# A change to a kernel

A Trainium2 kernel in raw Bass. Each change is traced through the code before it is run; then its result is given, and at the end why.

## The inputs

From the reference program:

~~~python
D_MODEL = 1024
BATCH = 1
SEQ = 256
DEPTH = 2
N_MIXERS = 3
D_PLE = 256
NORM_EPS = 1e-6
Q_BLOCK = 128
NEG_INF = -1e30
MLA_HEADS = 16
MLA_Q_RANK = 384
MLA_KV_RANK = 256
MLA_NOPE = 64
MLA_ROPE = 32
MLA_V = 64
ROPE_THETA = 10000.0
DIL_PATTERNS = ((128, 1), (512, 4), (2048, 16))
DIL_GROUPS = len(DIL_PATTERNS)
DIL_HEADS = 16
DIL_HEAD_DIM = 64
REL_BUCKETS = 32
REL_MAX_DIST = 2048
FOX_HEADS = 16
FOX_HEAD_DIM = 64
D_FF = -(-8 * D_MODEL // (3 * 256)) * 256
HEAD_DIM = 64
N_MIX_HEADS = D_MODEL // HEAD_DIM
CONV_WIDTH = D_MODEL // 4
CONV_GROUPS = CONV_WIDTH // HEAD_DIM
RET_HEADS = (N_MIX_HEADS - CONV_GROUPS) // 2
MOBA_HEADS = N_MIX_HEADS - CONV_GROUPS - RET_HEADS
RET_WIDTH = RET_HEADS * HEAD_DIM
MOBA_WIDTH = MOBA_HEADS * HEAD_DIM
IN_COLS = 4 * RET_WIDTH + 3 * MOBA_WIDTH + 3 * CONV_WIDTH
CONV_K = 3
RET_CHUNK = 128
MOBA_BLOCK = 256
MOBA_TOPK = 3
MOBA_Q_CHUNK = 16
REL_MAX_DIST_2 = 128
ROPE_BASE = 10000.0
DN_ALPHA = (2.0 * DEPTH) ** 0.25
def setup_inputs(seed=0):
    out = dict(first_inputs(seed))
    for name, value in second_inputs(seed + 1).items():
        if name != "x":
            out[name + "_2"] = value
    return out
def setup_inputs(seed=0):
    import zlib
    import numpy as np
    out = dict(_drawn_inputs(seed))
    spreads = {}
    factors = {'rel_bias_2': 4.709}
    for name, (base, spread) in spreads.items():
        noise = np.random.default_rng([zlib.crc32(name.encode()), seed]).standard_normal(out[name].shape)
        drawn = base * np.exp(spread * noise) if base else spread * noise
        out[name] = jnp.asarray(drawn.astype(out[name].dtype))
    for name, factor in factors.items():
        out[name] = (out[name] * factor).astype(out[name].dtype)
    return out
~~~

## The kernel

This version passes the check below. Parts that the changes do not touch are left out, as marked.

~~~python
from contextlib import ExitStack, contextmanager
import math
import numpy as np
import concourse.bass as bass
from concourse import mybir
F32 = mybir.dt.float32
F32R = mybir.dt.float32r
I32 = mybir.dt.int32
BF16 = mybir.dt.bfloat16
ALU = mybir.AluOpType
ACT = mybir.ActivationFunctionType
AX = mybir.AxisListType
P = 128
SEQ = 256
TB = SEQ // P
# ... lines 16 to 24 left out
HOLD = 3
LANES = 3
MLA_Q, MLA_KV, NOPE, ROPE, MLA_V = 384, 256, 64, 32, 64
MLA_A = MLA_Q + MLA_KV + ROPE
MLA_HD = NOPE + ROPE
MLA_GROUP = 4
MLA_STEPS = 16 // MLA_GROUP
DIL = ((128, 1), (512, 4), (2048, 16))
NG = len(DIL)
PAIRS = 8
HD = 64
RH = 6
RW = RH * HD
BUCKETS = 32
CAUSAL_W = P + 2 * P
SPAN = 3 * P
NEG = -1e30
RMS_EPS, LN_EPS = 1e-6, 1e-5
ALPHA = 4.0 ** 0.25
MLA_WIDTHS = (3 * MLA_GROUP * MLA_HD, 2 * MLA_GROUP * NOPE, 2 * MLA_GROUP * MLA_V)
DIL_WIDTHS = (W, W, W, 3 * 384, 3 * 384, 2 * 384)
PROJ_N, FFN_OUT_N = KT // 2, FT // 2
TAIL1 = PROJ_N + FT + FFN_OUT_N + PROJ_N + 1
TAIL2 = PROJ_N + FT + FFN_OUT_N
MIX2_WIDTHS = (W,) * 9 + (3 * 384, 3 * 384, 2 * 384) + (W,) * 3
STAGES = (
    ("w_mla_a", 1, (W, W, W)),
    ("w_mla_heads", MLA_STEPS, MLA_WIDTHS),
    ("w_tail0", TAIL1 // GROUP, (W,) * GROUP),
    ("w_dil", PAIRS, DIL_WIDTHS),
    ("w_tail1", TAIL1 // GROUP, (W,) * GROUP),
    ("w_mix2", 1, MIX2_WIDTHS),
    ("w_tail2", TAIL2 // GROUP, (W,) * GROUP), ("w_tail2b", 1, (W,) * (TAIL2 % GROUP)),
    ("w_mix3", 1, MIX2_WIDTHS),
    ("w_tail3", TAIL2 // GROUP, (W,) * GROUP), ("w_tail3b", 1, (W,) * (TAIL2 % GROUP)),
)
CHUNKS = sum(n * len(ws) for _, n, ws in STAGES)
C_MLA_A = 0
PIECES = tuple((0, kt * BANK, BANK, kt) for kt in range(4)) + tuple((1, kt * BANK, BANK, kt) for kt in range(4)) + (
    (2, 0, 4 * (MLA_A - BANK), 0), (2, 4 * (MLA_A - BANK), 4 * (MLA_A - BANK), 4))
C_MLA = 3
C_ROWS = C_MLA + 3 + SLOTS
K_FIRST_AT = 1
WARM = 12
C_TAIL0 = C_MLA + MLA_STEPS * 3
C_DIL = C_TAIL0 + TAIL1
C_TAIL1 = C_DIL + PAIRS * 6
C_L2 = C_TAIL1 + TAIL1
C_L3 = C_L2 + len(MIX2_WIDTHS) + TAIL2
FIRST = (C_TAIL0, C_TAIL1, C_L2 + len(MIX2_WIDTHS), C_L3 + len(MIX2_WIDTHS))
C_WO = FIRST
C_IN = tuple(c + PROJ_N for c in FIRST)
C_OUT = tuple(c + FT for c in C_IN)
C_GATE = tuple(c + FFN_OUT_N for c in C_OUT[:2])
C_PROJ = tuple(c + PROJ_N for c in C_GATE)
C_MIX = (C_MLA_A, C_DIL, C_L2, C_L3)
TURN_TILES = (0, 5, 8, 8, 8, 8, 8, 8, 3, 8, 8, 3, 8)
(T_MLA, T_MLA_C, T_FFN0, T_PLE0, T_DIL, T_FFN1, T_PLE1,
 T_MIX2, T_RET2, T_FFN2, T_MIX3, T_RET3, T_FFN3) = range(len(TURN_TILES))
T_FFN = (T_FFN0, T_FFN1, T_FFN2, T_FFN3)
C_PARTS = (range(0, 1), range(1, 3), range(3, 5))
# ... lines 86 to 92 stand in the diff
Y_AT = {("wo", 0): (3, 5), ("wo", 1): (0, 3), ("out", 0): (0, 4), ("out", 1): (0, 4), ("out", 2): (0, 4), ("out", 3): (0, 4)}
PAIRS_AT = ((4, 5), (6, 7), (2, 3))
ROWS_AT = {T_FFN0: ((3, 4), (5, 6)), T_DIL: ((4,), (6,)), T_FFN1: ((0, 1), (3, 6)),
           T_FFN2: ((6, 7), (0, 1)), T_FFN3: ((6, 7), (0, 1))}
TURNED_AT = {t: (1, 3) if t == T_DIL else (2, 3, 0, 1) for t in ROWS_AT}
TWOS = {t: len(at[0]) for t, at in ROWS_AT.items()}
TWOS_BEFORE = {t: sum(TWOS[u] for u in ROWS_AT if u < t) for t in ROWS_AT}
BEGUN = {t: 2 * n for t, n in TWOS.items()}
BEGUN_BEFORE = {t: 2 * n for t, n in TWOS_BEFORE.items()}
D_NEAR, D_FAR = (1, 5), (3, 6)
D_TILE = (0, 1, 0)
PAIRED = tuple(FT - BEGUN[t] for t in T_FFN)
FIRST_OF = {T_FFN0: C_IN[0], T_DIL: C_DIL, T_FFN1: C_IN[1], T_FFN2: C_IN[2], T_FFN3: C_IN[3]}
R_AT = {T_FFN0: 7, T_DIL: 5, T_FFN1: 7}
BIAS_AT = ((7, 0), (7, 32), (7, 64), (7, 96))
GAINED = (T_MLA, T_MLA_C, T_FFN0, T_DIL, T_FFN1)
YS = (("wo", 0), ("out", 0), ("proj", 0), ("wo", 1), ("out", 1), ("proj", 1), ("wo", 2), ("out", 2), ("wo", 3), ("out", 3))
LN_YS = YS[6:]
def turn_at(t):
    return TURN_AT.get(t, (4, 5, 6, 7))
def turn_parts(t, tb):
    for k in range(TURN_HALVES[t]):
        b = tb * TURN_HALVES[t] + k
        yield b, turn_at(t)[b], C_PARTS[k] if t == T_MLA_C else range(4 * k, min(4 * k + 4, TURN_TILES[t]))
def y_at(name, l):
    return Y_AT.get((name, l), (0, 2))
def y_chunk(name, l):
    return {"wo": lambda: C_WO[l] + PROJ_N, "out": lambda: C_OUT[l] + FFN_OUT_N, "proj": lambda: C_PROJ[l] + 1}[name]() - 1
def rows_before(t):
    return 2 * TB * sum(u not in (T_RET2, T_RET3) for u in range(T_FFN0, t))
def rows_of(t, tb, half):
    return rows_before(t) + 2 * tb + half + 1
def build(nc, x, xT, pT, positions, inv_freq, gain_fm, gain_rows, onehot, rel_table, rel_table_2, causal, decay,
          ret_cos, ret_sin, ffn_conv, mix_conv, identity, weights, out):
    heads_all = NG * 16 + RH
    bias_rows = nc.dram_tensor("bias_rows", [heads_all, SPAN], F32, kind="Internal").ap()
    bias_tiles = nc.dram_tensor("bias_tiles", [heads_all, P, 2 * P], F32, kind="Internal").ap()
    ctx = ExitStack()
    with ctx:
        def sb(name, shape, dt=F32, at=ctx):
            return at.enter_context(nc.sbuf_tensor(name, shape, dt))
        def sem(name):
            return ctx.enter_context(nc.semaphore(name))
        with ExitStack() as part:
            raw = sb("raw", [P, SLOTS, W], F32, part)
        w_lo = sb("w_lo", [P, SLOTS, W], F32R)
        w_hi = sb("w_hi", [P, SLOTS, W], F32R)
        h = sb("h", [P, TB, D])
        t1 = sb("t1", [P, TB, D])
        xt_both = sb("xt_both", [P, 2, KT, SEQ], F32R)
        xt_hi, xt_lo = xt_both[:, 0], xt_both[:, 1]
        ot_hi = sb("ot_hi", [P, KT, SEQ], F32R)
        ot_lo = sb("ot_lo", [P, KT, SEQ], F32R)
        p_raw = sb("p_raw", [P, 2, 2, SEQ])
        gbuf = sb("gbuf", [P, 2, D])
        ident = sb("ident", [P, P])
        mask = sb("mask", [P, CAUSAL_W])
        gains = sb("gains", [P, len(GAINED), KT])
        fconv = sb("fconv", [P, 2, FT, 3])
        mconv = sb("mconv", [P, 2, 2, 3])
        rcos = sb("rcos", [P, TB, HD // 2])
# ... lines 154 to 156 left out
        inv_f = sb("inv_f", [P, ROPE // 2])
        cos_p = sb("cos_p", [P, TB, ROPE // 2])
        sin_p = sb("sin_p", [P, TB, ROPE // 2])
# ... lines 160 to 180 left out
        with ExitStack() as part:
            oneh = sb("oneh", [BUCKETS + 1, NG + 1, SPAN], F32, part)
            brow = sb("brow", [96 + RH, NG + 1, SPAN], F32, part)
            ang = sb("ang", [P, 3, TB, ROPE // 2], F32, part)
            a_rows = sb("a_rows", [P, TB, MLA_A], F32, part)
            k_rot = sb("k_rot", [P, TB, ROPE], F32, part)
            rtmp = sb("rtmp", [P, 4, TB, MLA_GROUP, ROPE // 2], F32, part)
# ... lines 188 to 219 left out
        psum = ctx.enter_context(nc.psum_tensor("psum", [P, 8, BANK], F32))
# ... lines 221 to 229 left out
        def table_of(tab, turns, t, kt):
            return tab[:, turns.index(t), kt:kt + 1]
# ... lines 232 to 255 left out
        bias_src_in = sem("bias_src_in")
# ... lines 257 to 286 left out
        ang_ready = sem("ang_ready")
# ... lines 288 to 346 left out
        dve_step = sem("dve_step")
# ... lines 348 to 350 left out
        def _(sp):
# ... lines 352 to 376 left out
            sp.dma_start(oneh[:, :, :], onehot).then_inc(bias_src_in, 16)
            sp.wait_ge(table_set, 1)
            sp.dma_start(table[0:BUCKETS, 0:NG * 16], rel_table).then_inc(bias_src_in, 16)
            sp.dma_start(table[0:BUCKETS, NG * 16:], rel_table_2).then_inc(bias_src_in, 16)
# ... lines 381 to 447 left out
        def _(pe):
# ... lines 449 to 465 left out
            def arrive(t, tb, kt):
                if t == T_MLA_C and kt in (0, 1):
                    pe.wait_ge(xt_ready, BANKS_BEFORE[t] + tb * TURN_HALVES[t] + kt + 1)
                elif t not in (None, T_MLA_C) and kt % 4 == 0:
# ... lines 470 to 489 left out
            def begin_tiles(t, c, then):
                twos = TWOS[t]
                def part(k, views, tb, midway=lambda: None):
                    tok = slice(tb * P, (tb + 1) * P)
                    bank = ROWS_AT[t][tb][k]
                    for half, (hi, lo) in enumerate(views):
                        for j in range(KT // 2):
                            kt = half * KT // 2 + j
                            arrive(t, tb, kt)
                            ins = split_x(psum[:, bank, :], xt_hi[:, kt, tok], xt_lo[:, kt, tok],
# ... lines 500 to 527 left out
            def tiles_product(c, bank):
                hi, lo = chunk(c, 2 * P)
                for half in range(2):
                    f = slice(half * P, (half + 1) * P)
                    for kt in range(KT):
                        ins = split_w(psum[:, bank, half * SEQ:(half + 1) * SEQ], hi[:, kt, f], lo[:, kt, f],
                                      xt_hi[:, kt, :], xt_lo[:, kt, :], kt == 0, kt == KT - 1)
                ins.then_inc(chunk_used, 1)
            def paired_product(c, banks, second=lambda: None):
# ... lines 537 to 544 left out
                for f, both in parts:
                    for kt in range(KT):
                        mm(both[:, 0], lo[:, kt, f], xt_hi[:, kt, :], False, False)
# ... lines 548 to 623 left out
            xt = (xt_hi, xt_lo)
            def ffn(l):
# ... lines 626 to 641 left out
                    wide_chunk(C_OUT[l], m, FFN_OUT_N, (ht_hi, ht_lo), y_at("out", l),
                               second=(lambda: pe.wait_ge(hidden_ready, l * FT + FT - 2)) if m == 0 else lambda: None)
                pe.wait_ge(hidden_ready, l * FT + FT)
                wide_end(C_OUT[l], FFN_OUT_N, (ht_hi, ht_lo), y_at("out", l), (T_PLE0, T_PLE1, T_MIX3, None)[l], l >= 2)
            ot = (ot_hi, ot_lo)
            def wo(l, m):
                wide_chunk(C_WO[l], m, PROJ_N, ot, y_at("wo", l), l >= 2)
            def wo_part(l, m):
                hi, lo = chunk(C_WO[l] + m, D)
                return lambda tb, midway=None: wide_block(tb, m, hi, lo, PROJ_N, ot, y_at("wo", l), False, midway)
            def ple(l, t, then):
                gate_at, proj_at = (0, 2), (4, 6)
                def gate_part(m, hi, lo, tb):
                    arrive(t, tb, 0)
                    arrive(t, tb, 4)
                    return wide_block(tb, m, hi, lo, PROJ_N, xt, gate_at)
                begin(t, range(C_GATE[l], C_GATE[l] + 3), D, gate_part)
                gate3 = chunk(C_GATE[l] + 3, D)
                wide_block(0, 3, *gate3, PROJ_N, xt, gate_at).then_inc(gate0_ready, 1)
                pe.wait_ge(p_ready, l + 1)
                proj = chunk(C_PROJ[l], D)
                wide_block(0, 0, *proj, 1, ot, proj_at).then_inc(y0_ready, 1)
                wide_block(1, 3, *gate3, PROJ_N, xt, gate_at).then_inc(chunk_used, 1)
                turn_block(then, 0)
                wide_block(1, 0, *proj, 1, ot, proj_at).then_inc(chunk_used, 1)
            def a_first(kt):
                pe.wait_ge(x_lo_ready, kt + 1)
                pe.wait_ge(piece_hi, kt + 1)
                c, at, n, _ = PIECES[kt]
                cols, start, stop = slice(at, at + n), kt == 0, kt == KT - 1
                hi, lo = w_hi[:, c, cols], w_lo[:, c, cols]
                for tb in range(TB):
                    tok = slice(tb * P, (tb + 1) * P)
                    mm(psum[:, 2 * tb, :], xt_hi[:, kt, tok], hi, start, False)
                    mm(psum[:, 2 * tb, :], xt_lo[:, kt, tok], hi, False, False)
                pe.wait_ge(piece_lo, kt + 1)
                for tb in range(TB):
                    ins = mm(psum[:, 2 * tb, :], xt_hi[:, kt, tb * P:(tb + 1) * P], lo, False, stop)
                if kt % 4 == 3:
                    ins.then_inc(chunk_used, 1)
            def a_rest():
                n = MLA_A - BANK
                hi, lo = chunk(2, n)
                for tb in range(TB):
                    tok = slice(tb * P, (tb + 1) * P)
                    for kt in range(KT):
                        if tb == 0 and kt % 4 == 0:
                            pe.wait_ge(piece_lo, KT + kt // 4 + 1)
                        ins = split_x(psum[:, 2 * tb + 1, 0:n], xt_hi[:, kt, tok], xt_lo[:, kt, tok], hi[:, kt, :], lo[:, kt, :],
                                      kt == 0, kt == KT - 1)
                    if tb == 0:
                        ins.then_inc(a0_ready, 1)
                ins.then_inc(chunk_used, 1)
            pe.wait_ge(warm_set, 1)
            for _ in range(WARM):
                mm(psum[:, 3, :], warm[:, 0:P], warm, True, True)
            for kt in range(KT):
                a_first(kt)
            a_rest()
            pe.wait_ge(ident_in, 16)
            def bias(g):
                n, (bank, at) = 16 if g < NG else RH, BIAS_AT[g]
# ... lines 704 to 711 stand in the diff
                rows_product(c, gq, range(3), xt, [psum[:, 3, 0:gq], psum[:, 4, 0:gq]], True, True, t)
                if t is not None:
                    pe.wait_ge(xt_ready, BANKS_BEFORE[t] + TURN_BANKS[t])
                kv = (xt_hi[:, 3:5, :], xt_lo[:, 3:5, :])
                rows_product(c + 1, gk, range(2), kv, [psum[:, 5, 0:gk], psum[:, 5, gk:2 * gk]], True, True)
                rows_product(c + 2, gk, range(2), kv, [psum[:, 6, 0:gk], psum[:, 6, gk:2 * gk]], True, True)
            def turn_heads(rows, at):
                for hh in range(MLA_GROUP):
                    for tb in range(TB):
                        bank, off = at + hh // 2, (hh % 2) * SEQ + tb * P
                        ins = nc.tensor.transpose(psum[0:MLA_HD, bank, off:off + P], rows[:, tb, hh, :], ident[:, :])
                return ins
            def mla_turn_first():
                pe.wait_ge(k_roped, 1)
                pe.wait_ge(k_copied, 1)
                turn_heads(k_rows, K_FIRST_AT).then_inc(k_turned, 1)
                pe.wait_ge(roped, 1)
                turn_heads(q_rows, 3).then_inc(q_turned, 1)
                pe.wait_ge(heads_copied, 1)
            def mla_turn(step):
                pe.wait_ge(roped, step + 1)
                turn_heads(q_rows, 3).then_inc(q_turned, 1)
                pe.wait_ge(heads_copied, step + 1)
                turn_heads(k_rows, 5).then_inc(k_turned, 1)
            def mla_scores(step, first=False):
                if not first:
                    pe.wait_ge(over_ready, step)
                pe.wait_ge(q_ready, step + 1)
                pe.wait_ge(k_ready, step + 1)
                for hh in range(MLA_GROUP):
                    ins = mm(psum[:, 0, hh * P:(hh + 1) * P], qT[:, hh, 0:P], kT[:, hh, 0:P], True, True)
                ins.then_inc(scored, 1)
                for hh in range(MLA_GROUP):
                    ins = mm(flat[:, BANK + hh * SEQ:BANK + (hh + 1) * SEQ], qT[:, hh, P:SEQ], kT[:, hh, :], True, True)
                ins.then_inc(scored, 1)
            def spread(bank, off, qb, head0):
                for hh in range(2):
                    rows = slice(64 * hh, 64 * hh + 64)
                    inverse = rinv_q[:, qb, head0 + hh:head0 + hh + 1]
                    ins = mm(psum[rows, bank, off:off + P], inverse.to_broadcast([P, HD]), ident[:, :], True, True)
                return ins
            def mla_probs(step):
                pe.wait_ge(exped, 2 * step + 2)
                for j in range(3 * MLA_GROUP):
                    ins = nc.tensor.transpose(flat[:, j * P:(j + 1) * P], prob0[:, j * P:(j + 1) * P], ident[:, :])
                ins.then_inc(p_turned, 1)
            def mla_sum(step, bank_free):
                pe.wait_ge(pt_ready, step + 1)
                pe.wait_ge(sums_inverted, step + 1)
                for j in range(MLA_GROUP // 2):
                    for qb in range(2):
                        ins = spread(0, j * SEQ + qb * P, qb, 2 * j)
                ins.then_inc(sums_spread, 1)
                pe.wait_ge(heads_copied, step + 1)
                bank_free()
                for hh in range(MLA_GROUP):
                    rows = slice(64 * (hh % 2), 64 * (hh % 2) + 64)
                    off = (hh // 2) * SEQ
                    far = MLA_GROUP + 2 * hh
                    mm(psum[rows, 7, off:off + P], v_rows[:, step % 2, 0, hh, :], probT0[:, hh, :], True, True)
                    mm(psum[rows, 7, off + P:off + SEQ], v_rows[:, step % 2, 0, hh, :], probT0[:, far, :], True, False)
                    ins = mm(psum[rows, 7, off + P:off + SEQ], v_rows[:, step % 2, 1, hh, :], probT0[:, far + 1, :], False, True)
# ... lines 774 to 781 stand in the diff
            mla_probs(0)
            mla_turn(1)
            mla_sum(0, lambda: pe.wait_ge(brow_out, NG + 1))
            for step in range(1, MLA_STEPS - 1):
                mla_scores(step)
                mla_gemm(step + 1)
                mla_probs(step)
                mla_turn(step + 1)
                mla_sum(step, lambda: pe.wait_ge(ot_ready, step))
            last = MLA_STEPS - 1
            mla_scores(last)
            pe.wait_ge(ot_ready, 1)
            wo(0, 0)
            pe.wait_ge(ot_ready, 2)
            wo1 = wo_part(0, 1)
            wo1(0, lambda: mla_probs(last))
            mla_sum(last, lambda: None)
            pe.wait_ge(ot_ready, 3)
            wo2 = wo_part(0, 2)
            wo2(0)
            pe.wait_ge(ot_ready, last + 1)
            wo3 = wo_part(0, 3)
            wo3(0).then_inc(y0_ready, 1)
            wo1(1).then_inc(chunk_used, 1)
            wo2(1).then_inc(chunk_used, 1)
            turn_block(T_FFN0, 0)
            wo3(1).then_inc(chunk_used, 1)
            ffn(0)
            ple(0, T_PLE0, T_DIL)
            def d_tiles(u, pair, turn_last=None):
                if u == 1 and pair > 0:
                    pe.wait_ge(d_maxed, 4 * pair - 2)
                if u == 2 and pair > 0:
                    pe.wait_ge(dqk_copied, NG * pair + 1)
                elif pair > 0:
                    pe.wait_ge(dqk_copied, NG * pair)
                def second():
                    if u == 0 and pair > 1:
                        pe.wait_ge(d_ready, pair - 1)
                    if turn_last is not None:
                        turn_last()
                paired_product(C_DIL + 6 * pair + u, (D_TILE[u], D_TILE[u] + 2), second)
            def d_values(n, pair):
                if n == 0 and pair > 0:
                    pe.wait_ge(d_maxed, 4 * pair - 2)
                    pe.wait_ge(dqk_copied, NG * pair + 2)
                elif n == 0:
                    pe.wait_ge(dqk_copied, BEGUN[T_DIL])
                kts = (range(0, 3), range(3, 6), range(6, 8))[n]
                rows_product(C_DIL + 6 * pair + 3 + n, 3 * P, kts, xt, [psum[:, 3, 0:3 * P], psum[:, 4, 0:3 * P]],
                             n == 0, n == 2)
            def d_near(hh, g):
                return psum[:, D_NEAR[hh], g * P:(g + 1) * P]
            def d_far(hh, g):
                at = D_FAR[hh] * BANK + g * SEQ
                return flat[:, at:at + SEQ]
            def d_scores(pair, par):
                pe.wait_ge(dqk_copied, NG * (pair + 1))
                if pair > 0:
                    pe.wait_ge(d_pt, 2 * pair)
                qk = [dqk[64 * hh:64 * hh + 64, par] for hh in range(2)]
                for g in range(NG):
# ... lines 844 to 889 left out
            def then(turn_last):
                turn_r(2, T_DIL)
                d_tiles(2, 0, turn_last)
            begin_tiles(T_DIL, C_DIL, then)
# ... lines 894 to 915 left out
            turn_block(T_FFN1, 0)
# ... lines 917 to 919 left out
            for l in (2, 3):
# ... lines 921 to 925 left out
                def mix_part(k, hi, lo, tb):
# ... lines 927 to 929 left out
                    for j in range(4):
                        kt = 4 * half + j
                        ins = split_x(mix_bank(b, tb), xt_hi[:, kt, tok], xt_lo[:, kt, tok], hi[:, j, :], lo[:, j, :],
# ... lines 933 to 1014 left out
        def _(act):
# ... lines 1016 to 1025 left out
            def turn_hi_block(t, dst, tb):
                tok = slice(tb * P, (tb + 1) * P)
                for b, at, kts in turn_parts(t, tb):
                    act.wait_ge(turned, BANKS_BEFORE[t] + b + 1)
                    for n, kt in enumerate(kts):
                        src = psum[:, at, n * P:(n + 1) * P]
                        if t in GAINED:
                            ins = nc.scalar.activation(dst[:, kt, tok], src, ACT.Copy, scale=table_of(gains, GAINED, t, kt))
                    if t not in GAINED:
                        ins = nc.scalar.activation(dst[:, kts.start:kts.stop, tok],
                                                   psum[:, at, 0:len(kts) * P].rearrange("p (k t) -> p k t", t=P), ACT.Copy)
                    ins.then_inc(turned_hi, 1)
# ... lines 1038 to 1050 left out
            def border(t, y, c, normed):
                twos = TWOS.get(t, 0)
                for tb in range(TB):
# ... lines 1054 to 1058 left out
                    turn_hi_block(t, xt_hi, tb)
# ... lines 1060 to 1076 left out
            def ffn(l):
# ... lines 1078 to 1094 left out
                if l < 2:
                    act.wait_ge(p_in, 16)
                    nc.scalar.activation(ot_hi[:, 0:2, :], p_raw[:, l], ACT.Copy).then_inc(p_hi_ready, 1)
                else:
                    load_norm(2 * (l - 2) + 1)
                for m in range(1, FFN_OUT_N - 1):
                    ahead(C_OUT[l] + m, LEAD)
                last = C_OUT[l] + FFN_OUT_N - 1
                if l < 2:
                    border((T_PLE0, T_PLE1)[l], ("out", l), last, False)
                elif l == 2:
                    border(T_MIX3, None, last, False)
            def load_norm(count):
                act.wait_ge(rows_ready, rows_of((T_FFN2, T_MIX3, T_FFN3)[count - 1], TB - 1, 1))
                for slot in range(2):
                    load_gain(4 + 2 * count + slot, slot)
            def ple(l, then):
                for m in range(PROJ_N - 1):
                    ahead(C_GATE[l] + m, LEAD)
                for tb in range(TB):
                    if tb == 0:
                        act.wait_ge(gate0_ready, l + 1)
                    else:
                        ahead(C_GATE[l] + PROJ_N - 1, LEAD)
                        act.wait_ge(chunk_used, C_PROJ[l])
                    nc.scalar.activation(t1[:, tb, :], flat[:, 2 * tb * BANK:(2 * tb + 2) * BANK],
                                         ACT.Sigmoid).then_inc(sig_ready, 1)
                border(then, None, C_PROJ[l], then == T_DIL)
            pieces = [0]
            def hi_piece(count=1):
                for k in range(pieces[0], pieces[0] + count):
                    c, at, n, _ = PIECES[k]
                    act.wait_ge(piece_in[k], 16)
                    nc.scalar.activation(w_hi[:, c, at:at + n], raw[:, c, at:at + n], ACT.Copy).then_inc(piece_hi, 1)
                pieces[0] += count
            act.wait_ge(warm_set, 1)
            nc.scalar.activation(preset[:, 4:5], warm[:, 0:1].bitcast(F32), ACT.Copy)
            act.wait_ge(gains_in, 16)
            for kt in range(KT):
                if kt % 2 == 0:
                    act.wait_ge(xT_in[kt // 2], 16)
                nc.scalar.activation(xt_hi[:, kt, :], x_cols[:, kt, :], ACT.Copy,
                                     scale=table_of(gains, GAINED, T_MLA, kt)).then_inc(x_hi_ready, 1)
                hi_piece()
            hi_piece(2)
            for tb in range(TB):
                act.wait_ge(x_in[tb], 16)
                h_squares(tb)
            ahead(C_MLA)
            load_gain(0, 0)
            load_gain(1, 1)
            ahead(C_MLA, 2)
            def a_squares(tb):
                nc.scalar.activation(unused[tb][:, 0:MLA_Q], a_rows[:, tb, 0:MLA_Q], ACT.Square, scale=MLA_Q ** -0.5,
                                     accum_out=stat[:, tb:tb + 1])
                nc.scalar.activation(unused[tb][:, MLA_Q:MLA_Q + MLA_KV], a_rows[:, tb, MLA_Q:MLA_Q + MLA_KV],
                                     ACT.Square, scale=MLA_KV ** -0.5,
                                     accum_out=stat[:, TB + tb:TB + tb + 1]).then_inc(squared, 1)
            act.wait_ge(a0_ready, 1)
            nc.scalar.activation(a_rows[:, 0, :], flat[:, 0:MLA_A], ACT.Copy).then_inc(a0_copied, 1)
            act.wait_ge(ang_ready, 1)
            nc.scalar.activation(sin_p[:, :, :], ang[:, 0], ACT.Sin)
# ... lines 1157 to 1166 stand in the diff
                nc.scalar.activation(brow[at:at + n, g, :], psum[at:at + n, bank, 0:SPAN], ACT.Copy).then_inc(brow_out, 1)
            gq, gk = MLA_GROUP * MLA_HD, MLA_GROUP * NOPE
            def mla_heads(at):
                c = C_MLA + 3 * at
                if at == 0:
                    ahead(c)
                    act.wait_ge(ra_ready, 1)
                elif at == 1:
                    mla_exp(0, 0)
                    ahead(c, 3)
                else:
                    ahead(c, 3)
                    mla_exp(at - 1, 0)
                act.wait_ge(chunk_used, c + 1)
                for tb in range(TB):
                    ins = nc.scalar.activation(q_rows[:, tb, :, :].rearrange("p h d -> p (h d)"), psum[:, 3 + tb, 0:gq],
                                               ACT.Copy, scale=rstd[:, 4 + tb:5 + tb])
                ins.then_inc(q_copied, 1)
                if at > 0:
                    mla_exp(at - 1, 1)
                act.wait_ge(chunk_used, c + 2)
                for tb in range(TB):
                    ins = nc.scalar.activation(k_rows[:, tb, :, 0:NOPE],
                                               psum[:, 5, tb * gk:(tb + 1) * gk].rearrange("p (h d) -> p h d", d=NOPE), ACT.Copy,
                                               scale=rstd[:, 6 + tb:7 + tb])
                if at == 0:
                    ins.then_inc(k_copied, 1)
                act.wait_ge(chunk_used, c + 3)
                if at > 1:
                    act.wait_ge(o_summed, at - 1)
                for tb in range(TB):
                    ins = nc.scalar.activation(v_rows[:, at % 2, tb, :, :].rearrange("p h d -> p (h d)"),
                                               psum[:, 6, tb * gk:(tb + 1) * gk], ACT.Copy, scale=rstd[:, 6 + tb:7 + tb])
                ins.then_inc(heads_copied, 1)
                if at == 0:
                    ahead(c + 1)
            def mla_qT(step):
                act.wait_ge(q_turned, step + 1)
                nc.scalar.activation(qT[:, :, :].rearrange("p h t -> p (h t)"), flat[0:MLA_HD, 3 * BANK:5 * BANK],
                                     ACT.Copy).then_inc(q_ready, 1)
            def mla_exp(step, qb):
                act.wait_ge(maxed, 2 * step + qb + 1)
                for hh in range(MLA_GROUP):
                    part = (slice(hh * P, (hh + 1) * P) if qb == 0
                            else slice(MLA_GROUP * P + hh * SEQ, MLA_GROUP * P + (hh + 1) * SEQ))
                    m = qb * MLA_GROUP + hh
                    ins = nc.scalar.activation(prob0[:, part], prob0[:, part], ACT.Exp, bias=nmax[:, m:m + 1],
                                               accum_out=rsum_q[:, qb, hh:hh + 1])
                ins.then_inc(exped, 1)
            def mla_pT(step):
                act.wait_ge(p_turned, step + 1)
                nc.scalar.activation(probT0[:, :, :].rearrange("p j q -> p (j q)"), flat[:, 0:3 * BANK],
                                     ACT.Copy).then_inc(pt_ready, 1)
            def mla_out(step):
                act.wait_ge(o_scaled, step + 1)
                nc.scalar.activation(ot_hi[:, bass.ds(2 * step, 2), :].rearrange("p j t -> p (j t)"), psum[:, 7, :],
                                     ACT.Copy).then_inc(o_hi, 1)
            mla_heads(0)
            mla_qT(0)
            for g in range(NG + 1):
                bias_copy(g)
            ahead(C_MLA + 2)
# ... lines 1229 to 1254 left out
            border(T_FFN0, ("wo", 0), C_WO[0] + 3, True)
            load_gain(2, 0)
            ffn(0)
            ple(0, T_DIL)
# ... lines 1259 to 1276 left out
            def d_exp(pair, hh):
                for qb, part in enumerate((slice(0, 3 * P), slice(3 * P, 9 * P))):
                    act.wait_ge(d_maxed, 4 * pair + 2 * hh + qb + 1)
                    col = 2 * hh + qb
                    nc.scalar.activation(prob1[:, hh, part], prob1[:, hh, part], ACT.Exp, bias=nmax[:, col:col + 1],
# ... lines 1282 to 1341 left out
            border(T_FFN1, ("wo", 1), C_WO[1] + 3, True)
# ... lines 1343 to 1346 left out
            for l in (2, 3):
# ... lines 1348 to 1384 left out
                for m in range(2 * RH):
                    part = sc2[:, m % RH, near if m < RH else far]
                    ins = nc.scalar.activation(part, part, ACT.Exp, bias=nmax[:, m:m + 1], accum_out=rsum[:, m:m + 1])
# ... lines 1388 to 1404 left out
                for tb in range(TB):
                    turn_hi_block((T_RET2, T_RET3)[n], ot_hi, tb)
# ... lines 1407 to 1411 left out
        def _(dve):
# ... lines 1413 to 1471 left out
            def add_rms_y(y, slot, load, t):
                dve.wait_ge(g_in[slot], 16 * load)
                for tb in range(TB):
# ... lines 1475 to 1492 left out
                    turn_lo_block(t, xt_hi, xt_lo, tb)
# ... lines 1494 to 1556 left out
                if l < 2:
                    dve.wait_ge(p_in, 16)
                    dve.wait_ge(p_hi_ready, l + 1)
                    v.tensor_tensor(ot_lo[:, 0:2, :], p_raw[:, l], ot_hi[:, 0:2, :].bitcast(F32), ALU.subtract).then_inc(p_ready, 1)
            def ple(l, then):
                for tb in range(TB):
                    dve.wait_ge(sig_ready, TB * l + tb + 1)
                    y_ready(("proj", l), tb)
                    rows = flat[:, (4 + 2 * tb) * BANK:(6 + 2 * tb) * BANK]
                    for half in range(2):
                        cols = slice(half * BANK, (half + 1) * BANK)
                        step(v.tensor_tensor(rows[:, cols], rows[:, cols], t1[:, tb, cols], ALU.mult))
                        v.tensor_tensor(h[:, tb, cols], rows[:, cols], h[:, tb, cols], ALU.add).then_inc(rows_ready, 1)
                    turn_lo_block(then, xt_hi, xt_lo, tb)
            def layer_norm(y, load, t=None):
                for tb in range(TB):
                    rows = y_rows(y, tb)
                    for half in range(2):
                        if half == 0:
                            dve.wait_ge(y_half_ready, TB * LN_YS.index(y) + tb + 1)
                        else:
                            y_ready(y, tb)
                        cols = slice(half * BANK, (half + 1) * BANK)
                        step(v.scalar_tensor_tensor(rows[:, cols], h[:, tb, cols], ALPHA, rows[:, cols], ALU.mult, ALU.add))
                        ins = v.bn_stats(bn6[:, tb, half, :], rows[:, cols])
                    step(ins)
                    step(v.bn_aggr(mv[:, tb, :], bn6[:, tb, :, :]))
                    if tb == 0:
                        for slot in range(2):
                            dve.wait_ge(g_in[slot], 16 * load)
                    rounds = [of_col(tb)]
                    step(v.tensor_scalar(rounds[0][0], mv[:, tb, 1:2], LN_EPS, None, ALU.add))
                    rsqrt_begin(rounds)
                    step(v.scalar_tensor_tensor(rows, rows, mv[:, tb, 0:1], gbuf[:, 0, :], ALU.subtract, ALU.mult))
                    step(rsqrt_end(rounds))
                    for half in range(2):
                        cols = slice(half * BANK, (half + 1) * BANK)
                        v.scalar_tensor_tensor(h[:, tb, cols], rows[:, cols], rstd[:, tb:tb + 1], gbuf[:, 1, cols],
                                               ALU.mult, ALU.add).then_inc(rows_ready, 1)
                    if t is not None:
                        turn_lo_block(t, xt_hi, xt_lo, tb)
            def rotate(x1, x2, cos, sin, tmp):
                v.tensor_tensor(tmp[0], x1, cos, ALU.mult)
                v.tensor_tensor(tmp[1], x2, sin, ALU.mult)
                v.tensor_tensor(tmp[2], x2, cos, ALU.mult)
                step(v.tensor_tensor(tmp[3], x1, sin, ALU.mult))
                v.tensor_tensor(x1, tmp[0], tmp[1], ALU.subtract)
                return v.tensor_tensor(x2, tmp[2], tmp[3], ALU.add)
            v.memset(warm.bitcast(F32), 0.0).then_inc(warm_set, 1)
            v.memset(table[:, :], 1.0).then_inc(table_set, 1)
            dve.wait_ge(gains_in, 16)
            for kt in range(KT):
                if kt % 2 == 0:
                    dve.wait_ge(xT_in[kt // 2], 16)
                full = psum[:, 4 + kt % 4, kt // 4 * SEQ:kt // 4 * SEQ + SEQ]
                step(v.tensor_scalar(full, x_cols[:, kt, :], table_of(gains, GAINED, T_MLA, kt), None, ALU.mult))
                dve.wait_ge(x_hi_ready, kt + 1)
                v.tensor_tensor(xt_lo[:, kt, :], full, xt_hi[:, kt, :].bitcast(F32), ALU.subtract).then_inc(x_lo_ready, 1)
            dve.wait_ge(ang_in, 32)
            two_pi = 2 * math.pi
            c1 = 6.28125
# ... lines 1618 to 1624 stand in the diff
                step(v.tensor_scalar(ang[:, 0, tb, :], inv_f[:, :], pos_f[:, tb:tb + 1], None, ALU.mult))
            step(v.tensor_scalar(turns, ang[:, 0], 1 / two_pi, rounder, ALU.mult, ALU.add))
            step(v.tensor_scalar(turns, turns, rounder, None, ALU.subtract))
            for part in (c1, c2, c3):
                step(v.scalar_tensor_tensor(ang[:, 0], turns, -part, ang[:, 0], ALU.mult, ALU.add))
            step(v.tensor_scalar(kept, ang[:, 0], 3.1415925, -3.1415925, ALU.min, ALU.max))
            v.tensor_scalar(ang[:, 0], kept, 1.0, None, ALU.mult)
            step(v.tensor_scalar(ang[:, 2], kept, -1.0, None, ALU.mult))
            step(v.tensor_tensor(size, kept, ang[:, 2], ALU.max))
            v.tensor_scalar(ang[:, 1], size, -1.0, math.pi / 2, ALU.mult, ALU.add).then_inc(ang_ready, 1)
            e_r, r_r, half_r, w_r = [k[:, 8:8 + TB] for k in (var, rstd, nhalf, newton)]
            dve.wait_ge(h_squared, TB)
            step(v.tensor_scalar(e_r, stat[:, 2 * TB:3 * TB], RMS_EPS, None, ALU.add))
            step(rsqrt_begin([(e_r, r_r, half_r, w_r)]))
            for n in range(3):
                step(v.tensor_tensor(w_r, r_r, r_r, ALU.mult))
                step(v.tensor_tensor(w_r, w_r, half_r, ALU.mult))
                ins = v.scalar_tensor_tensor(r_r, w_r, 1.5, r_r, ALU.add, ALU.mult)
                if n < 2:
                    step(ins)
            ins.then_inc(r0_ready, 1)
            dve.wait_ge(chunk_used, 3)
            v.tensor_copy(a_rows[:, 1, :], flat[:, 2 * BANK:2 * BANK + MLA_A]).then_inc(a1_copied, 1)
            turn_lo(T_MLA_C, xt_hi, xt_lo)
            squares[0] = 2
            dve.wait_ge(r0_ready, 1)
            dve.wait_ge(a0_copied, 1)
            dve.wait_ge(a1_copied, 1)
            dve.wait_ge(sincos, 1)
            half = ROPE // 2
            for tb in range(TB):
                ins = v.tensor_scalar(k_rot[:, tb, :], a_rows[:, tb, MLA_Q + MLA_KV:], rstd[:, 8 + tb:9 + tb], None, ALU.mult)
            step(ins)
            step(rotate(k_rot[:, :, 0:half], k_rot[:, :, half:], cos_p[:, :, :], sin_p[:, :, :],
                        [rtmp[:, k, :, 0, :] for k in range(4)]))
            v.tensor_copy(k_rows[:, :, :, NOPE:], k_rot[:, :, :].unsqueeze(2).to_broadcast([P, TB, MLA_GROUP, ROPE])).then_inc(k_roped, 1)
            near4, far4 = slice(0, MLA_GROUP * P), slice(MLA_GROUP * P, MLA_GROUP * CAUSAL_W)
            def mla_rope(at):
                heads = [P, TB, MLA_GROUP, half]
                dve.wait_ge(q_copied, at + 1)
                rotate(q_rows[:, :, :, NOPE:NOPE + half], q_rows[:, :, :, NOPE + half:],
                       cos_p[:, :, :].unsqueeze(2).to_broadcast(heads), sin_p[:, :, :].unsqueeze(2).to_broadcast(heads),
                       [rtmp[:, k] for k in range(4)]).then_inc(roped, 1)
            def mla_kT(at, bank=5):
                dve.wait_ge(k_turned, at + 1)
                v.tensor_copy(kT[:, :, :].rearrange("p h t -> p (h t)"),
                              flat[0:MLA_HD, bank * BANK:(bank + 2) * BANK]).then_inc(k_ready, 1)
            def mla_softmax(at):
                parts = ((near4, psum[:, 0, :], mask[:, 0:P], P), (far4, flat[:, BANK:3 * BANK], mask[:, P:], SEQ))
                of = lambda tile, qb: tile[:, qb * MLA_GROUP:(qb + 1) * MLA_GROUP]
                dve.wait_ge(mask_in, 16)
                for qb, (part, src, msk, k) in enumerate(parts):
                    dve.wait_ge(scored, 2 * at + qb + 1)
                    step(v.scalar_tensor_tensor(by_head(prob0[:, part], k), by_head(src, k), MLA_HD ** -0.5,
                                                msk.unsqueeze(1).to_broadcast([P, MLA_GROUP, k]), ALU.mult, ALU.add))
                    v.tensor_reduce(of(nmax, qb), by_head(prob0[:, part], k), AX.X, ALU.max, negate=True).then_inc(maxed, 1)
            def mla_invert(at):
                dve.wait_ge(exped, 2 * at + 2)
                v.reciprocal(rinv_q[:, :, :], rsum_q[:, :, :]).then_inc(sums_inverted, 1)
            def mla_out(at):
                dve.wait_ge(sums_spread, at + 1)
# ... lines 1686 to 1707 left out
            add_rms_y(("wo", 0), 0, 1, T_FFN0)
            rms_r()
            r_rows(rb_ffn, 1, T_FFN0)
            ffn(0)
            add_rms_y(("out", 0), 1, 1, T_PLE0)
            ple(0, T_DIL)
            rms_r()
            r_rows(rb_dil, 2, T_DIL)
            def d_qk(u, par, pair, begun=False):
                if begun:
                    dve.wait_ge(rows_turned, BEGUN_BEFORE[T_DIL] + u + 1)
                    v.tensor_tensor(dqk[:, par, u], psum[:, TURNED_AT[T_DIL][u], :].rearrange("p (a t) -> p a t", a=2),
                                    rb_dil[:, :].unsqueeze(1).to_broadcast([P, 2, SEQ]), ALU.mult).then_inc(dqk_copied, 1)
                else:
                    halves = [psum[:, D_TILE[u] + 2 * half, 0:SEQ] for half in range(2)]
                    dve.wait_ge(d_rest_ready, 2 * (NG * pair + u - BEGUN[T_DIL] + 1))
# ... lines 1724 to 1732 left out
            def d_step(pair, par, loads, begun=True, ahead=True):
# ... lines 1734 to 1737 left out
                for hh in range(2):
                    bias = dbias[:, par, hh, :]
# ... lines 1740 to 1742 left out
                    for qb, (part, src) in enumerate(parts):
# ... lines 1744 to 1747 left out
                        step(v.scalar_tensor_tensor(out, src, HD ** -0.5, bias[:, part], ALU.mult, ALU.add))
# ... lines 1749 to 1758 left out
            for u in range(NG):
                d_qk(u, 0, 0, u < BEGUN[T_DIL])
# ... lines 1761 to 1766 left out
            add_rms_y(("wo", 1), 0, 2, T_FFN1)
            rms_r()
            r_rows(rb_ffn, 3, T_FFN1)
# ... lines 1770 to 1773 left out
            for l in (2, 3):
                n = l - 2
                c = C_MIX[l]
                for part in range(2):
# ... lines 1778 to 1780 left out
                    size = TB * RH * HD // 2
                    tmp = [t1[:, :, :].rearrange("p b f -> p (b f)")[:, k * size:(k + 1) * size]
# ... lines 1783 to 1876 left out
def constants():
# ... lines 1878 to 1887 left out
    inv_mla = (np.float32(10000.0) ** (-np.arange(ROPE // 2, dtype=np.float32) / np.float32(ROPE // 2))).astype(np.float32)
    return {
        "causal": causal, "decay": decay, "ret_cos": rows(np.cos(ang)), "ret_sin": rows(np.sin(ang)),
        "inv_freq": np.ascontiguousarray(np.broadcast_to(inv_mla, (P, ROPE // 2))),
# ... lines 1892 to 1913 left out
def pack(a):
# ... lines 1915 to 1931 left out
    for i in range(PAIRS):
        at = lambda g, kind: (3 * g + kind) * D + i * P
        vcols = np.concatenate([np.arange(at(g, 2), at(g, 2) + P) for g in range(NG)])
        tiles = begun(wd, TWOS[T_DIL] if i == 0 else 0, NG, at(0, 0), at(0, 1), 3 * D)
# ... lines 1936 to 1948 left out
def kernel(**inputs):
# ... lines 1950 to 1956 left out
    by_turn = {T_MLA: feat(norm_g[0, 0]), T_MLA_C: c_gain, T_FFN0: feat(norm_g[0, 2]),
               T_DIL: feat(norm_g[1, 0]), T_FFN1: feat(norm_g[1, 2])}
# ... lines 1959 to 1981 left out
~~~

## The check

Each version is built for the chip and then run in the instruction-level simulator with its race detector on. The run must end, and the outputs must be finite and agree with the reference within bounds. A version can fail by a data race, a semaphore race, a deadlock, NaN or inf, wrong values, a read of memory that it has not written, or a refusal by the build. The simulator fills memory that was never written with NaN and refuses most reads of bytes that still belong to an earlier tile. The race detector takes semaphore waits and drains, with what follows from them, as order. Queue order serves between TensorE's matmuls and transposes, except in the row-tile case below; on another engine it does not order a compute instruction's write after an earlier compute instruction's read, whatever the distance. It also counts as data races, when nothing orders them, two engines on one PSUM bank and 32-partition quadrant, reads included; two matmuls from different row tiles of one tiling mode into one bank and quadrant; and two Pool instructions in which different Q7 cores both read or both write the same 16 partitions, the cores being counted from each operand's start partition. A wait on an engine's compute instruction covers its earlier compute instructions. Most reads of SBUF or PSUM bytes last written under another tensor's name are refused, padding included.

## Change 1, to the kernel above

~~~diff
--- before.py
+++ after.py
@@ -86,7 +86,7 @@
 TURN_HALVES = tuple(len(C_PARTS) if t == T_MLA_C else (n + 3) // 4 for t, n in enumerate(TURN_TILES))
 TURN_BANKS = tuple(TB * n for n in TURN_HALVES)
 BANKS_BEFORE = tuple(sum(TURN_BANKS[:t]) for t in range(len(TURN_TILES)))
-TURN_AT = {T_MLA_C: (0, 1, 7, 2, 5, 6), T_PLE0: (2, 3, 6, 7), T_FFN0: (7, 0, 1, 2), T_DIL: (0, 1, 2, 3), T_FFN1: (5, 6, 7, 2),
+TURN_AT = {T_MLA_C: (0, 1, 4, 2, 5, 6), T_PLE0: (2, 3, 6, 7), T_FFN0: (7, 0, 1, 2), T_DIL: (0, 1, 2, 3), T_FFN1: (5, 6, 7, 2),
            T_PLE1: (2, 3, 6, 7), T_MIX3: (2, 3, 6, 7), T_MIX2: (0, 1, 2, 3),
            T_FFN2: (4, 5, 2, 3), T_FFN3: (4, 5, 2, 3),
            T_RET2: (6, 7), T_RET3: (6, 7)}
@@ -704,8 +704,11 @@
                 mm(psum[at:at + n, bank, 0:SPAN], table[:, 16 * g:16 * g + n], oneh[:, g, :], True, True).then_inc(bias_made, 1)
             pe.wait_ge(a0_copied, 1)
             turn_tiles(T_MLA_C, 0, a_rows)
+            pe.wait_ge(bias_src_in, 48)
+            bias(0)
             pe.wait_ge(a1_copied, 1)
             turn_tiles(T_MLA_C, 1, a_rows)
+            bias(1)
             gq, gk = MLA_GROUP * MLA_HD, MLA_GROUP * NOPE
             def mla_gemm(at, t=None):
                 c = C_MLA + 3 * at
@@ -774,8 +777,7 @@
                 ins.then_inc(o_summed, 1)
             mla_gemm(0, T_MLA_C)
             mla_turn_first()
-            pe.wait_ge(bias_src_in, 48)
-            for g in range(NG + 1):
+            for g in range(2, NG + 1):
                 bias(g)
             mla_scores(0, True)
             mla_gemm(1)
@@ -1157,10 +1159,10 @@
             nc.scalar.activation(cos_p[:, :, :], ang[:, 1], ACT.Sin).then_inc(sincos, 1)
             act.wait_ge(a0_copied, 1)
             a_squares(0)
-            turn_hi_block(T_MLA_C, xt_hi, 0)
             act.wait_ge(a1_copied, 1)
             a_squares(1)
-            turn_hi_block(T_MLA_C, xt_hi, 1)
+            for tb in range(TB):
+                turn_hi_block(T_MLA_C, xt_hi, tb)
             def bias_copy(g):
                 n, (bank, at) = 16 if g < NG else RH, BIAS_AT[g]
                 act.wait_ge(bias_made, g + 1)
@@ -1618,7 +1620,7 @@
             c2 = float(np.float32(np.round((two_pi - c1) * 2 ** 20) / 2 ** 20))
             c3 = float(np.float32(two_pi - c1 - c2))
             rounder = 1.5 * 2 ** 23
-            turns, kept, size = [psum[:, 4, k * TB * ROPE // 2:(k + 1) * TB * ROPE // 2].rearrange("p (b f) -> p b f", b=TB)
+            turns, kept, size = [psum[:, 6, k * TB * ROPE // 2:(k + 1) * TB * ROPE // 2].rearrange("p (b f) -> p b f", b=TB)
                                  for k in range(3)]
             step(v.tensor_copy(pos_f[:, :], pos_i[:, :]))
             for tb in range(TB):
~~~

### Trace

1. The diff, in order.
 - `TURN_AT[T_MLA_C]`: third entry (tb 0, part 2) goes from bank 7 to bank 4.
 - TensorE: `wait_ge(bias_src_in, 48)` and `bias(0)` follow the tb 0 turn; `bias(1)` follows the tb 1 turn. Both write bank 7 and increment `bias_made`.
 - TensorE: the late loop is now `range(2, NG + 1)` and its wait is gone.
 - ScalarE: `turn_hi_block(..., 0)` moves behind the `a1_copied` wait and `a_squares(1)`.
 - VectorE: `turns, kept, size` move from bank 4 to bank 6, columns 0 to 95.

2. Turn layout. `TURN_HALVES` is 3, so tb 0 takes b = 0,1,2 in banks 0,1,4, and tb 1 takes b = 3,4,5 in banks 2,5,6. Producer and readers all derive banks from `turn_at`; counts are unchanged.

3. Can the tb 0 turn hit VectorE in bank 4? The x loop uses `4 + kt % 4`, so bank 4 serves kt 0 and 4. `a_first(7)` waits `x_lo_ready` 8, which covers both. The angle scratch might still be running when `a0_copied` arrives, since that comes from ScalarE. It now sits in bank 6, so nothing on VectorE touches bank 4 then.

4. Can bank 6 scratch collide? TensorE first writes bank 6 at b = 5, behind `a1_copied`. VectorE issues that copy after the last use of `turns, kept, size`, so the wait covers them. `a_first` and `a_rest` use banks 0 to 3, warm-up bank 3.
 On VectorE itself, kt 2 used columns 0:256 of bank 6 and kt 6 used 256:512. Is the write to `turns` ordered behind kt 2's read? The stepped `full` of kt 3 and later comes after it, and the stepped `pos_f` copy comes before the scratch write. Those waits cover it. The operands remain fp32, with one PSUM input per instruction where `turns` or `kept` is read.

5. Who next writes bank 4? `mla_gemm(0, T_MLA_C)` puts token block 1 in `psum[:, 4, 0:gq]`, gq = 384, while b = 2 was read from bank 4. Could that product overrun those reads? `arrive(t, 1, 0)` waits `BANKS_BEFORE + 3 + 0 + 1`, the fourth `xt_ready` of this turn. That lies past b = 2, which is the third. The low part subtracts the high part, so ScalarE's read also precedes it. The body of `rows_product` is left out; with `arrive` called before each block's first use, either nesting gives the value 4 before bank 4. `k/v` products into banks 5 and 6 wait for all six.

6. `bias(0)`: output bank 7, partitions 0:16. Earlier bank 7 users are x-loop kt 3 and 7, covered by `x_lo_ready` 8. The `T_MLA_C` turn no longer uses bank 7. `bias(1)` uses partitions 32:48. Later, `bias(2)` at 64 and `bias(3)` at 96 may run beside ScalarE copying quadrants 0 and 1; the Trainium skill's PSUM page says different quadrants of one bank do not collide. Each copy waits `bias_made` g+1, and issue order 0,1,2,3 keeps those counts.

7. Lifetime of the early bias. It stays in bank 7 across the gemm (3 to 6), the k turn (1,2), q turn (3,4) and scores (0 to 2). After the four biases, the next bank 7 writer shown is `mla_sum(0)`, after `brow_out` reaches NG + 1 = 4. `start=True` on each bias clears only its own quadrant, so nothing is lost.

8. Source bytes: three DMAs give 48, and the table DMAs follow `table_set`. The wait stands before `bias(0)`, and queue order carries it to bias 1, 2 and 3. Could the earlier wait deadlock? Those SP DMAs wait on `table_set`, an early VectorE memset. SP lines 352 to 376 are left out, but no printed wait there needs a later TensorE result.

9. ScalarE move: `turn_hi_block(0)` now waits for `a1_copied`. VectorE gives that after `chunk_used` 3, from `a_rest`, before `turn_lo`. TensorE issued `a_rest` before any turn, so there is no cycle. Writing `xt_hi` tokens 0:128 later stays ordered behind `a_rest`, through the wait for `turned`. `a_squares(1)` reads copied `a_rows` and writes `unused[1]`, whose definition is left out; its order against VectorE's copy is kept. TensorE can fill all six turn banks without waiting on a reader, as they are distinct.

10. Weighing: the riskiest new access is the gemm's write of bank 4 over the turned tile, closed by `arrive` at count 4. Next is bank 6 scratch, closed by `a1_copied`. The printed lines leave no open fault; the forecast is a pass.

Verdict before the run: it passes the check (chance of passing: 88 in 100).

### Result

The version passed the check.

## Why change 1 passed

A near version failed with a data race:

~~~text
PsumBankConflict: PSUM bank conflict (core 0): PE WRITE(psum) and the earlier DVE READ(psum) both use PSUM bank 4, partitions 0-31, and nothing orders them: the earlier instruction is DVE instruction #31 and engine PE is only synchronized with DVE instructions through #18.
Prior Instruction I-11333 : DVE TensorScalarPtr wait:S[dve_step]>=19 out=[dt.float32@ang_set+32:[[96, 128], [1, 32]]] in=[dt.float32@psum_set+2112:[[4096, 128], [1, 32]], -1, 1.5707963267948966] op0=AluOpType.mult reverse0=False op1=AluOpType.add reverse1=False apply_transpose=False is_tensor_scalar_addr=False is_scalar_tensor_tensor=False is_tensor_tensor_scan=False negate_second_output=False  update:S[ang_ready]++1
[cut]
~~~

From that version to this one:

~~~diff
--- before.py
+++ after.py
@@ -1621,5 +1621,5 @@
             c3 = float(np.float32(two_pi - c1 - c2))
             rounder = 1.5 * 2 ** 23
-            turns, kept, size = [psum[:, 4, k * TB * ROPE // 2:(k + 1) * TB * ROPE // 2].rearrange("p (b f) -> p b f", b=TB)
+            turns, kept, size = [psum[:, 6, k * TB * ROPE // 2:(k + 1) * TB * ROPE // 2].rearrange("p (b f) -> p b f", b=TB)
                                  for k in range(3)]
             step(v.tensor_copy(pos_f[:, :], pos_i[:, :]))
~~~

The easiest place to break is bank 4 on the first token block's turn. `TURN_AT` moves that block's third bank from 7 to 4, and TensorE fills it after only `pe.wait_ge(a0_copied, 1)`. ScalarE gives that count, and it says nothing about VectorE's angle arithmetic. TensorE's newest VectorE wait is then `x_lo_ready` 8.

The line that keeps it right is `psum[:, 6, ...]` for `turns, kept, size`. In the turn, bank 6 is written only for the second block, behind `pe.wait_ge(a1_copied, 1)`. That increment sits on a VectorE copy issued after the last read of `size`.

The near version differs only there, with the scratch in bank 4. Its message names a DVE read at psum offset 2112. That is 4 × 512 + 64, the start of `size`, read by the instruction that raises `ang_ready`. Counting two memsets and eight pairs gives 18 for the last `xt_lo` subtract, and counting on gives 31 for this read, matching the message. The PE instruction is cut; likely it is the first block's turn.

The deciding rule, two engines on one bank and quadrant without order, comes from the message; the Trainium skill's PSUM page also calls it a hardware error. The old kernel kept the scratch in bank 4 safely, because TensorE's first write there came in `mla_gemm(0, T_MLA_C)`, after `xt_ready` counts that VectorE gives later.

The trace in hindsight. The forecast was right. Steps 3 and 4 decided it: they separate the `a0_copied` gate from VectorE's progress and place the scratch behind `a1_copied`. Recounted: the scratch is 3 × 32 = 96 columns, the bank 4 product waits for the fourth `xt_ready` of the turn, and `chunk_used` reaches 3 in `a_rest`. Step 5 rested on the left-out body of `rows_product`, step 8 on left-out SP lines, and step 9 on the left-out definition of `unused`. The pass settles these three doubts for the simulator; none was run on a chip.

To carry over. When a turn or product moves to another PSUM bank, list every other engine's scratch in that bank and check that the new writer's waits reach that engine's last read. A semaphore raised by a third engine covers it only if that engine's own waits, directly or through a chain of other engines' waits, reach the read.
